# A change to a kernel

A Trainium2 kernel in raw Bass. Each change is traced through the code before it is run; then its result is given, and at the end why.

## The inputs

From the reference program:

~~~python
D_MODEL = 1024
BATCH = 1
SEQ = 256
DEPTH = 2
CHUNK = 64
Q_BLOCK = 128
P_DIM = 256
MLA_HEADS = 8
MLA_NOPE = 64
MLA_ROPE = 32
MLA_V = 64
Q_LORA = 256
KV_LORA = 256
ROPE_BASE = 10000.0
SB_HEADS = 8
SB_DIM = 64
FOX_HEADS = 16
FOX_DIM = 64
D_FF = ((-(-8 * D_MODEL // 3)) + 255) // 256 * 256
DEEPNORM_ALPHA = (2.0 * DEPTH) ** 0.25
DEEPNORM_BETA = (8.0 * DEPTH) ** -0.25
N_EVEN = (DEPTH + 1) // 2
N_ODD = DEPTH // 2
IN_A = Q_LORA + KV_LORA + MLA_ROPE
IN_B = 3 * SB_HEADS * SB_DIM
IN_C = 3 * FOX_HEADS * FOX_DIM + FOX_HEADS
MIX_A = MLA_HEADS * MLA_V + SB_HEADS * SB_DIM
MIX_C = FOX_HEADS * FOX_DIM
DEPTH_2 = 1
D_MIX = D_MODEL
RET_HEADS = 4
RET_DK = 128
RET_DV = 128
RET_CHUNK = 128
NSA_HEADS = 8
NSA_KV_GROUPS = 2
NSA_HPG = NSA_HEADS // NSA_KV_GROUPS
NSA_DH = 64
CMP_LEN = 32
CMP_STRIDE = 16
CMP_HID = 256
SEL_BLOCK = 64
SEL_TOPN = 16
WINDOW = 512
FORCED_SCORE = 1e9
ROPE_THETA = 10000.0
PEER_HEADS = 8
PEER_NKEYS = 128
PEER_TOPK = 16
PEER_DQ = 256
def setup_inputs(seed=0):
    out = dict(first_inputs(seed))
    for name, value in second_inputs(seed + 1).items():
        if name != "x":
            out[name + "_2"] = value
    return out
def setup_inputs(seed=0):
    import zlib
    import numpy as np
    out = dict(_drawn_inputs(seed))
    spreads = {}
    factors = {'a_q_norm': 8.0,
     'a_kv_norm': 8.0,
     'ple_b_gate': 8.0,
     'b_ada_2': 3.448,
     'g_norm_mix_2': 8.0,
     'pe_cmp_k_2': 8.0,
     'pe_cmp_v_2': 8.0,
     'w_cmp_k1_2': 3.569,
     'b_cmp_k1_2': 8.0,
     'w_cmp_k2_2': 3.546,
     'b_cmp_v1_2': 40.966,
     'g_norm_ffn_2': 7.647,
     'g_norm_final_2': 7.789}
    for name, (base, spread) in spreads.items():
        noise = np.random.default_rng([zlib.crc32(name.encode()), seed]).standard_normal(out[name].shape)
        drawn = base * np.exp(spread * noise) if base else spread * noise
        out[name] = __import__('jax').numpy.asarray(drawn.astype(out[name].dtype))
    for name, factor in factors.items():
        out[name] = (out[name] * factor).astype(out[name].dtype)
    return out
~~~

## The kernel

This version passes the check below. Parts that the changes do not touch are left out, as marked.

~~~python
from contextlib import ExitStack
import numpy as np
import concourse.bass as bass
from concourse import mybir
F32 = mybir.dt.float32
F32R = mybir.dt.float32r
U32 = mybir.dt.uint32
ALU = mybir.AluOpType
ACT = mybir.ActivationFunctionType
AX = mybir.AxisListType
ENG = mybir.EngineType
P = 128
S = 256
NT = S // P
D = 1024
KD = D // P
HALF = 512
# ... lines 18 to 20 left out
NH = 8
DH = 64
FOXH = 16
CHUNK = 64
NOPE, ROPE = 64, 32
QKD = NOPE + ROPE
# ... lines 27 to 41 left out
TINY = float(np.finfo(np.float32).tiny)
KEEP = {}
# ... lines 44 to 60 left out
class Lane:
    def __init__(self, nc, engine, name):
        self.e, self.sem, self.n, self.seen = engine, nc.alloc_semaphore(f"{name}_done"), 0, {}
    def did(self, instruction):
        instruction.then_inc(self.sem, 1)
        self.n += 1
        return (self.sem, self.n)
    def wait(self, *results):
        for r in results:
            if r is None:
                continue
            sem, value = r
            if self.seen.get(id(sem), 0) < value:
                self.e.wait_ge(sem, value)
                self.seen[id(sem)] = value
def build(nc, a, out):
# ... lines 77 to 79 left out
    T, C, V, G = pe.e, act.e, dve.e, pool.e
    lanes = (pe, act, dve, pool)
    base = ExitStack()
    def barrier(who=lanes):
        for lane in who:
            lane.wait(*[(o.sem, o.n) for o in lanes if o.n], used_to_now())
    def release():
        barrier((act, dve, pool))
    def sb(stack, name, shape, dt=F32):
        return stack.enter_context(nc.sbuf_tensor(name, shape, dt))
    def load(engine, dst, src, name):
        sem = nc.alloc_semaphore(f"ld_{name}")
        engine.dma_start(dst, src).then_inc(sem, 16)
        return (sem, 16)
    bank = [base.enter_context(nc.psum_tensor(f"bank{i}", [P, HALF], F32))[:, :] for i in range(8)]
# ... lines 95 to 97 left out
    xh = sb(base, "xh", [P, KD, S], F32R)
    xl = sb(base, "xl", [P, KD, S], F32R)
# ... lines 100 to 105 left out
    ident = keep[:, slice(*KEEP["ident"])]
    iota = keep[:, slice(*KEEP["iota"])]
    ones = keep[:, slice(*KEEP["ones"])]
    def vcol(name, k=0, n=1):
        return vec[:, VEC[name][0] + k:VEC[name][0] + k + n]
# ... lines 111 to 161 left out
        T.matmul(o, left[0], right[0], start=start, stop=False, skip_group_check=True)
        T.matmul(o, left[0], right[1], start=False, stop=False, skip_group_check=True)
        return T.matmul(o, left[1], right[0], start=False, stop=stop, skip_group_check=True)
    operand = {"ready": []}
# ... lines 166 to 168 left out
    def project(left, nk, dst, width=HALF, need=None, hold=False):
        per = PIECE // width
        for k0 in range(0, nk, per):
            def products(h, l, k0=k0):
                for kk in range(min(per, nk - k0)):
                    k = k0 + kk
                    if left[0] is xh:
                        need_x(k)
                    if need:
                        need(k)
                    for t in range(NT):
                        ts = slice(t * P, (t + 1) * P)
                        last = mm3(dst[t], (left[0][:, k, ts], left[1][:, k, ts]),
                                   (h[:, kk * width:(kk + 1) * width], l[:, kk * width:(kk + 1) * width]),
                                   k == 0, k == nk - 1)
                return last
            done = step(products, hold=hold and k0 + per >= nk)
        return done
    def feature_piece(dst, low=V):
        def products(h, l):
            for k in range(KD):
                need_x(k)
                last = mm3(dst, (h[:, k * P:(k + 1) * P], l[:, k * P:(k + 1) * P]),
                           (xh[:, k, :], xl[:, k, :]), k == 0, k == KD - 1)
            return last
        return step(products, low)
    ada = {"next": None, "turn": 0, "every": 2}
    def ada_step():
        n = ada["next"]
        ada["turn"] += 1
        if n is None or n > 6 * KD or not ada["every"] or ada["turn"] % ada["every"]:
            return
        if n < 6 * KD:
            act.wait(ada["done"][n - 2] if n >= 2 else None)
            C.dma_start(ada["tile"][n % 2][:, :], a["w_ada"][n]).then_inc(ada["sem"][n % 2], 16)
        if n >= 1:
            m = n - 1
            t = ada["tile"][m % 2]
            dve.wait((ada["sem"][m % 2], 16 * (m // 2 + 1)), ada["cond"])
            ada["done"].append(dve.did(V.tensor_tensor_reduce(
                out=t[:, :], in0=t[:, :], in1=ada["silu_c"][:, :], scale=1.0, scalar=0.0,
                op0=ALU.mult, op1=ALU.add, accum_out=mod[:, m:m + 1])))
        ada["next"] = n + 1
# ... lines 212 to 232 left out
    def split_banks(banks, turned, gain=None, bias=None, tmp=None):
# ... lines 234 to 254 left out
                operand["ready"].append(dve.did(V.tensor_tensor(xl[:, 2 * i:2 * i + 2, :], src, xh[:, 2 * i:2 * i + 2, :],
                                                                ALU.subtract)))
# ... lines 257 to 261 left out
    def name(s):
        uid[0] += 1
        return f"{s}_{uid[0]}"
# ... lines 265 to 273 left out
    def layer_norm_into_x(z, st, stats_done, g, b, rows, scope):
# ... lines 275 to 286 left out
        normed = []
# ... lines 288 to 292 left out
        turned = turn_tokens(z, bank[4:8], normed)
        lo = split_banks(bank[4:8], turned, lambda k: vcol(g, k), lambda k: vcol(b, k), tmp)
        pool.wait(*normed)
        G.wait_ge(*lo)
        for t in range(NT):
            m = pool.did(G.tensor_tensor(x[:, t, :], z[:, t, :], rows[0], ALU.mult))
            pool.wait(m)
            xd = pool.did(G.tensor_tensor(x[:, t, :], x[:, t, :], rows[1], ALU.add))
        return lo, xd
    def rope(dst, src, cos, sin, h, d, scope_tiles, ready, free=None):
        ta, tb = scope_tiles
        hd = d // 2
        cb = cos.unsqueeze(1).broadcast_to([P, h, d])
        s1 = sin[:, 0:hd].unsqueeze(1).broadcast_to([P, h, hd])
        s2 = sin[:, hd:d].unsqueeze(1).broadcast_to([P, h, hd])
        tav = ta[:, 0:h * d].rearrange("p (h d) -> p h d", h=h)
        tbv = tb[:, 0:h * d].rearrange("p (h d) -> p h d", h=h)
        dve.wait(*ready, free)
        V.tensor_tensor(tav, src, cb, ALU.mult)
        V.tensor_tensor(tbv[:, :, 0:hd], src[:, :, hd:d], s1, ALU.mult)
        m = dve.did(V.tensor_tensor(tbv[:, :, hd:d], src[:, :, 0:hd], s2, ALU.mult))
        pool.wait(m)
        return pool.did(G.tensor_tensor(dst, tav, tbv, ALU.add)), m
    def values(o_banks, col, dv, w, v):
        T.matmul(o_banks[0][:, col:col + dv], w[:, 0:P], v[0], start=True, stop=True, skip_group_check=True)
        T.matmul(o_banks[1][:, col:col + dv], w[:, P:2 * P], v[0], start=True, stop=False, skip_group_check=True)
        return T.matmul(o_banks[1][:, col:col + dv], w[:, 2 * P:3 * P], v[1], start=False, stop=True,
                        skip_group_check=True)
    def head_region(b, h):
        return b[(h % 2) * DH:(h % 2 + 1) * DH, (h // 2 % 2) * S:(h // 2 % 2 + 1) * S]
    def values_T(o, w, v, first=True, last=True):
        T.matmul(o, v[0], w[:, 0:S], start=first, stop=False, skip_group_check=True)
        return T.matmul(o[:, P:S], v[1], w[:, S:384], start=False, stop=last, skip_group_check=True)
    def new_operand():
        operand["ready"] = [None] * (KD // 2)
    def deliver(j, b, done):
        src = b[:, :].rearrange("p (a t) -> p a t", a=2)
        act.wait(done)
        hi = act.did(C.activation(xh[:, 2 * j:2 * j + 2, :], src, ACT.Copy))
# ... lines 332 to 416 stand in the diff
        sc = [sb(scope, f"{n}_s{i}", [P, 384]) for i in range(2)]
        pr = [sb(scope, f"{n}_p{i}", [P, 384]) for i in range(3)]
        pt = [sb(scope, f"{n}_t{i}", [P, 384]) for i in range(2)]
        nm = sb(scope, f"{n}_m", [P, len(units), NT])
        sums = sb(scope, f"{n}_sum", [P, len(units), NT])
        rec = sb(scope, f"{n}_rec", [P, len(units), NT])
        expd, normed, turned, moved, valued = {}, {}, {}, {}, {}
        for st in range(len(units) + 3):
            u = st
            if u < len(units):
                _, q, k, v, gate, _, _, ready = units[u]
                b = scores[u % 2]
                pe.wait(masked.get(u - 2), *ready())
                T.matmul(b[:, 0:P], q[:, 0:P], k[:, 0:P], start=True, stop=True, skip_group_check=True)
                scored = pe.did(T.matmul(b[:, P:3 * P], q[:, P:2 * P], k, start=True, stop=True,
                                         skip_group_check=True))
                dve.wait(scored, expd.get(u - 2))
                masked[u] = dve.did(V.scalar_tensor_tensor(sc[u % 2][:, :], b[:, 0:384], scale, mask,
                                                           ALU.mult, ALU.add))
                V.wait_ge(*masked[u])
                V.tensor_reduce(nm[:, u, 0:1], sc[u % 2][:, 0:P], AX.X, ALU.max, negate=True)
                mx = dve.did(V.tensor_reduce(nm[:, u, 1:2], sc[u % 2][:, P:384], AX.X, ALU.max, negate=True))
                act.wait(mx, turned.get(u - 3))
# ... lines 440 to 444 left out
            if 0 <= u < len(units):
                gate = units[u][4]
                V.wait_ge(*expd[u])
# ... lines 448 to 453 left out
                pool.wait(m, expd[u])
# ... lines 455 to 459 left out
            if 0 <= u < len(units):
                b = turns[u % 2]
                pe.wait(*normed[u], moved.get(u - 2))
# ... lines 463 to 465 left out
                lane = dve if u % 2 else act
                lane.wait(turned[u], valued.get(u - 2))
                if u % 2:
                    moved[u] = dve.did(V.tensor_copy(pt[u % 2][:, :], b[:, 0:384]))
                else:
                    moved[u] = act.did(C.activation(pt[u % 2][:, :], b[:, 0:384], ACT.Copy))
# ... lines 472 to 481 stand in the diff
                if h % 4 == 3 and last_of_head:
                    taken[h // 4] = give(h // 4, b, closing(h // 4) if closing else valued[u])
            fill(st)
        return scope
    def pair_turn(dst, src, ready, banks, scale=1.0):
        done = {}
        for j in range(len(src) // 2):
            b = banks[j % len(banks)]
            pe.wait(*ready, done.get(j - len(banks)))
            for kk in range(2):
                for t in range(NT):
                    s = src[2 * j + kk](t)
                    last = T.transpose(b[0:s.shape[1], kk * S + t * P:kk * S + (t + 1) * P], s, ident)
            tr = pe.did(last)
            rows = s.shape[1]
            act.wait(tr)
            done[j] = act.did(C.activation(dst[0:rows, 2 * j:2 * j + 2, :],
                                           b[0:rows, :].rearrange("p (a t) -> p a t", a=2), ACT.Copy,
                                           scale=scale))
        return done[len(src) // 2 - 1]
    early = ExitStack()
    con = sb(early, "con", [P, EARLY["_size"]])
    def cst(nm_, lo=0, n=None):
        b0, e0 = EARLY[nm_]
        return con[:, b0 + lo:(e0 if n is None else b0 + lo + n)]
    layers = ExitStack()
    rows = sb(layers, "rows", [P, 5, D])
    ada["tile"] = [sb(layers, f"ada{i}", [P, D]) for i in range(2)]
    ada["sem"] = [nc.alloc_semaphore(f"ada_landed{i}") for i in range(2)]
    ada["silu_c"] = sb(layers, "silu_c", [P, D])
# ... lines 512 to 515 left out
    for j in range(KD // 2):
        js = slice(2 * j, 2 * j + 2)
        act.wait(ld_xt[j])
        hi = act.did(C.activation(xh[:, js, :], xt_f[:, js, :], ACT.Copy))
        dve.wait(hi)
        operand["ready"].append(dve.did(V.tensor_tensor(xl[:, js, :], xt_f[:, js, :], xh[:, js, :], ALU.subtract)))
# ... lines 522 to 525 left out
    def load_behind(used, dst, src, nm_):
        G.wait_ge(s_used, used)
        return load(G, dst, src, nm_)
    ld_con = load_behind(1, con[:, :], a["early"], "early")
    ld_x = load_behind(3, x[:, :, :], a["x_tm"], "x_tm")
    later = {}
    def mixer_a():
        scope = ExitStack()
        sbv = sb(scope, "sb_v", [P, NT, HALF])
        va = sb(scope, "va", [P, NT, HALF])
        qT = sb(scope, "qa_T", [P, NH, S])
# ... lines 537 to 697 stand in the diff
        qT = sb(scope, "foxq_T", [P, FOXH, S])
        kT = sb(scope, "foxk_T", [P, FOXH, S])
        vv = sb(scope, "fox_v", [P, NT, D])
        fz = sb(scope, "fox_f", [FOXH, S])
        fa = sb(scope, "fox_a", [FOXH, S])
# ... lines 703 to 712 left out
        ab = act.did(C.activation(fa[:, :], fz[:, :], ACT.Abs))
        C.wait_ge(*ab)
        ex = act.did(C.activation(fe[:, :], fa[:, :], ACT.Exp, scale=-1.0))
        C.wait_ge(*ex)
        ln = act.did(C.activation(fe[:, :], fe[:, :], ACT.Ln, bias=1.0))
        V.wait_ge(*ln)
# ... lines 719 to 722 left out
        cum = dve.did(V.tensor_scalar(fcum[:, :], fcum[:, :], -float(DH ** 0.5), None, ALU.mult))
        G.wait_ge(*cum)
# ... lines 725 to 728 left out
        mixed, masked, split_mix = {}, {}, {}
        def two_k(dst, j, left, need, hold=False):
# ... lines 731 to 741 left out
        def give(j, b, done):
            src = b[:, :].rearrange("p (a t) -> p a t", a=2)
            C.wait_ge(*done)
            hi = act.did(C.activation(mh[:, 2 * j:2 * j + 2, :], src, ACT.Copy))
            V.wait_ge(*hi)
            return dve.did(V.tensor_tensor(ml[:, 2 * j:2 * j + 2, :], src, mh[:, 2 * j:2 * j + 2, :], ALU.subtract))
        def v_piece(g, j):
            b = bank[6:8]
            if j == 0:
                pe.wait(copied.get("k"), copied.get("q"))
# ... lines 752 to 756 left out
        def head_piece(kind, m):
            b, dst = (bank[6], qT) if kind == "q" else (bank[7], kT)
            pe.wait(copied.get(kind), copied.get(("v", 0)), copied.get(("v", 1)))
# ... lines 760 to 764 left out
        def out_piece(g, j):
# ... lines 766 to 768 left out
            if j == 0 and g == 1:
                pe.wait(masked[FOXH - 2], masked[FOXH - 1])
# ... lines 771 to 776 left out
        def fill(st):
            if st % 2 and st < 17:
                ada_step()
            if st == 0:
                head_piece("q", 2)
                head_piece("k", 2)
            elif st < 3:
                head_piece("qk"[st - 1], 3)
            elif st < 7:
                v_piece(1, st - 3)
                if st == 6:
                    head_piece("q", 4)
            elif st < 13:
                if st == 7:
                    head_piece("k", 4)
                    head_piece("q", 5)
                else:
                    head_piece("kq"[st % 2], (st + 3) // 2)
            elif st < 16:
                out_piece(0, st - 13)
            else:
                out_piece(1, st - 16)
        units = [(h, qT[0:DH + 1, h, :], kT[0:DH + 1, h, :], [vv[:, s, h * DH:(h + 1) * DH] for s in range(2)],
                  None, True, True,
                  lambda h=h: (copied["q", h], copied["k", h], qone, ld_cum)) for h in range(FOXH)]
        inner = softmax_stream(units, cst("causal"), DH ** -0.5, bank[0:2], bank[2:4], bank[4:6], split_mix, give,
                               masked, fill)
# ... lines 804 to 861 left out
        sums = [bank[6], bank[7], bank[1], bank[4]]
# ... lines 863 to 892 left out
        done = []
# ... lines 894 to 916 left out
        scope = ExitStack()
        st = sb(scope, f"stats_mix{layer}", [P, NT, 2, 6])
# ... lines 919 to 930 left out
        lo, xd = layer_norm_into_x(z, st, sd, f"ln1_g{layer}", f"ln1_b{layer}", (rows[:, 0, :], rows[:, 1, :]), scope)
        scope.close()
        ada["every"] = 2
        scope = ExitStack()
        st = sb(scope, f"stats{layer}", [P, NT, 2, 6])
        ple_operand = ple_load(scope, layer)
        sd = ffn(z, st, scope, layer, xd)
        lo, xd = layer_norm_into_x(z, st, sd, f"ln2_g{layer}", f"ln2_b{layer}", (rows[:, 2, :], rows[:, 3, :]), scope)
# ... lines 939 to 950 left out
        done = ple(scope, layer, layer == 1, ple_operand, xd)
# ... lines 952 to 954 left out
    def rms_operand(scope, which, x_done, banks, sq=None):
# ... lines 956 to 972 left out
        normed = [act.did(C.activation(sq[:, 0, :], x[:, 0, :], ACT.Copy, scale=rr[:, 0:1])),
                  dve.did(V.tensor_scalar(sq[:, 1, :], x[:, 1, :], rr[:, 1:2], None, ALU.mult))]
        turned = turn_tokens(sq, banks, normed)
# ... lines 976 to 997 left out
    scope = ExitStack()
    ga1_row = sb(scope, "ga1", [P, D])
    row_diag = sb(scope, "row_diag", [P, KD, P])
    inner = ExitStack()
# ... lines 1002 to 1007 left out
    kdup = {n: sb(inner, f"kdup_{n}", [P, NT, 2, 2, DH]) for n in ("kc", "vc", "ks", "kw")}
# ... lines 1009 to 1015 left out
    kT = {n: sb(inner, f"kT_{n}", [P, 2, S]) for n in kdup}
# ... lines 1017 to 1047 left out
    zr = act.did(C.activation(zrow[:, :], vblk[0:1, 0, 0:2, :].rearrange("p a d -> p (a d)"), ACT.Copy))
    read, added, turned_in = {}, {}, {}
    def quarter(b, left, k0, need, hold=False):
# ... lines 1051 to 1080 left out
    def rotated_quarter(n, b, h, d, kind, y, r, free=None):
        rope_quarter(n, b, h, d, kind, y)
        pool.wait(free)
        added[n] = added["last"] = pool.did(G.tensor_tensor(rot[r][:, :, :].rearrange("p t c -> p (t c)"), rtab[0][:, :],
                                                            rtab[1][:, :], ALU.add))
    def turn_quarter(n, r, b, dst, free):
        pe.wait(added[n], free)
        for kk in range(2):
# ... lines 1089 to 1162 left out
        last = T.transpose(bank[5][:, S + t * 32:S + t * 32 + 3 * NH], gt_f[:, t * P:(t + 1) * P], ident[0:3 * NH, 0:3 * NH])
# ... lines 1164 to 1168 left out
    split_mix, masked, cmp_in, copied, decayed = {}, {}, {}, {}, {}
    def give(j, b, done):
        src = b[:, :].rearrange("p (a t) -> p a t", a=2)
        C.wait_ge(*done)
        hi = act.did(C.activation(mh[:, 2 * j:2 * j + 2, :], src, ACT.Copy))
        V.wait_ge(*hi)
        split_mix[j] = dve.did(V.tensor_tensor(ml[:, 2 * j:2 * j + 2, :], src, mh[:, 2 * j:2 * j + 2, :], ALU.subtract))
        return split_mix[j]
# ... lines 1177 to 1220 left out
    def cmp_keys(b):
        pe.wait(cmp_in["hid", "kc"], ld_cmp2)
# ... lines 1223 to 1271 left out
    def cmp_turn(b):
        pe.wait(cmp_in["weights"], cmp_in["scores"])
        for j in range(2):
            for t in range(NT):
                last = T.transpose(b[:, j * S + t * P:j * S + (t + 1) * P],
                                   pc_[:, t, 4 * j:4 * j + 4, :].rearrange("p h c -> p (h c)"), ident)
        p_ = pe.did(last)
# ... lines 1279 to 1285 stand in the diff
        pe.wait(cmp_in["turned"], cmp_in["v"])
        for pair_ in range(2):
            last = T.matmul(bank[4][:, pair_ * S:(pair_ + 1) * S], vblk[:, g, 2 * pair_:2 * pair_ + 2, :].rearrange("p h d -> p (h d)"),
                            pcT[:, g, :], start=False, stop=pair_ == 1, skip_group_check=True)
        return pe.did(last)
    def ret_scores(h, b, free):
        pe.wait(turned_in["rq0"], turned_in["rq1"], turned_in["rk0"], turned_in["rk1"] if h >= 2 else None, free)
        T.matmul(b[:, 0:S], rkT[:, h, 0:P], rqT[:, h, :], start=True, stop=True, skip_group_check=True)
        decayed["scores", h] = pe.did(T.matmul(b[:, S:384], rkT[:, h, P:S], rqT[:, h, P:S], start=True, stop=True,
                                               skip_group_check=True))
# ... lines 1296 to 1305 left out
    def ret_stats():
# ... lines 1307 to 1317 left out
        G.wait_ge(*e)
# ... lines 1319 to 1335 left out
        for kk in range(2):
# ... lines 1337 to 1345 left out
    def out_piece(g, half, free=None, hold=False):
        pe.wait(free)
        return quarter(outs_of[g], (mh, ml), 4 * half, lambda k: pe.wait(split_mix[k // 2]), hold)
# ... lines 1349 to 1432 left out
    units = []
    for h in range(NH):
        rows_ = slice((h % 2) * DH, (h % 2 + 1) * DH)
        for branch, kn, vt in ((1, "ks", nvs), (2, "kw", nvw)):
            units.append((h, nqT[rows_, h // 2, :], kT[kn][rows_, h // 4, :],
                          [vt[:, s_, (h // 4) * DH:(h // 4 + 1) * DH] for s_ in range(2)],
                          gt[:, :, branch * NH + h], branch == 1, branch == 2,
# ... lines 1440 to 1446 stand in the diff
    for g in range(4):
        if g == 3:
            out_piece(3, 0)
        y = out_piece(g, 1, hold=g == 3)
        gs = slice(g * QC, (g + 1) * QC)
        V.wait_ge(*y)
# ... lines 1453 to 1456 left out
        xd = dve.did(V.tensor_tensor(x[:, :, gs], x[:, :, gs], resid[g % 2][:, :, :], ALU.add))
# ... lines 1458 to 1461 left out
    scope = ExitStack()
# ... lines 1463 to 1468 left out
    WA = sb(peer, "weighted", [P, NE, S])
# ... lines 1470 to 1493 left out
    moved, scored, copied = {}, {}, {}
    for st in range(2 * PH + 1):
        ph = st
        if ph < 2 * PH:
            b = bank[ph % 2]
            pe.wait(moved.get(ph - 2))
            if ph == 0:
                G.wait_ge(s_low, pos["q"] + AHEAD)
            y = feature_piece(b[:, 0:S], low=G)
            act.wait(y, scored.get(ph - 2))
# ... lines 1504 to 1507 left out
        pe.wait(moved[ph], ld_keys, copied.get(ph - 2))
# ... lines 1509 to 1512 left out
        scored[ph] = pe.did(last)
        act.wait(scored[ph], top.get(ph - 2))
# ... lines 1515 to 1530 left out
    def down(q, s, u, n, first=False):
# ... lines 1532 to 1553 left out
    TV = carve(NT, PH, TOPK)
# ... lines 1555 to 1580 left out
        s1 = dve.did(V.tensor_tensor(Wt[:, t, :, :], TV[:, t, :, :], TV[:, t, :, 0:1].broadcast_to([P, PH, TOPK]),
                                     ALU.subtract))
# ... lines 1583 to 1622 left out
    scope = ExitStack()
# ... lines 1624 to 1635 left out
    q1 = q0 + FIRST
# ... lines 1637 to 1661 left out
        lo = FIRST + g + 1
# ... lines 1663 to 1665 left out
        hi = FIRST + g + 1
        dst = WA[:, 0:hi, TB * g:TB * g + TB]
# ... lines 1668 to 1706 left out
    for lane in (act, dve):
# ... lines 1708 to 1794 left out
    for t in range(NT):
        for g in range(2):
# ... lines 1797 to 1800 left out
            xd = dve.did(V.tensor_tensor(x[:, t, gs], x[:, t, gs], y[:, t, gs], ALU.add))
# ... lines 1802 to 1849 left out
def two_tiles(w):
    k, n = w.shape
    return w.reshape(k // 256, 2, P, n // HALF, HALF).transpose(3, 0, 2, 1, 4).reshape(-1, P, PIECE)
# ... lines 1853 to 1856 left out
def eight_tiles(w):
    w = np.pad(w, ((0, 0), (0, -w.shape[1] % P)))
    return w.reshape(KD, P, -1, P).transpose(2, 1, 0, 3).reshape(-1, P, PIECE)
def between(a, b):
    return np.stack([a, b], 1).reshape(-1, P, PIECE)
# ... lines 1862 to 1865 left out
    return [eight_tiles(w[:, 3 * D:]), v[0], *heads(0), *heads(1), *heads(2), *heads(3), v[1],
            *heads(4), *heads(5), *heads(6), *heads(7), w_out[[0, 1, 2, 4, 5, 6, 3, 7]]]
def layouts(i):
    g = {k: np.asarray(v) for k, v in i.items()}
    a_in, c_in, w2_in = g["a_w_in"][0], g["c_w_in"][0], g["w_in_2"][0]
# ... lines 1871 to 1876 stand in the diff
    kv = w2_in[:, 2560:3328].reshape(D, 6, P)
# ... lines 1878 to 1886 stand in the diff
           eight_tiles(w2_in[:, 3328:]), quarters(w2_in[:, 0:512]),
           four_tiles(g["w_cmp_v1_2"][0]), four_tiles(g["w_cmp_k1_2"][0]), quarters(w2_in[:, 512:2048]),
           quarters(g["w_out_2"][0])[[0, 2, 4, 1, 3, 5, 6, 7]],
           eight_tiles(g["w_peer_q_2"][0]), experts]
    stream = np.concatenate(seq)
# ... lines 1892 to 1904 left out
    k2, v2 = g["w_cmp_k2_2"][0], g["w_cmp_v2_2"][0]
# ... lines 1906 to 1927 left out
~~~

## The check

Each version is built for the chip and then run in the instruction-level simulator with its race detector on. The run must end, and the outputs must be finite and agree with the reference within bounds. A version can fail by a data race, a semaphore race, a deadlock, NaN or inf, wrong values, a read of memory that it has not written, or a refusal by the build. The simulator fills memory that was never written with NaN and refuses most reads of bytes that still belong to an earlier tile.

## Change 1, to the kernel above

~~~diff
--- before.py
+++ after.py
@@ -332,85 +332,6 @@
         dve.wait(hi)
         operand["ready"][j] = dve.did(V.tensor_tensor(xl[:, 2 * j:2 * j + 2, :], src, xh[:, 2 * j:2 * j + 2, :],
                                                       ALU.subtract))
-    def softmax_heads(units, mask, scale, base, ready, opened_by=None):
-        n = name("sm")
-        scope = ExitStack()
-        sc = [sb(scope, f"{n}_s{i}", [P, 384]) for i in range(3)]
-        pr = [sb(scope, f"{n}_p{i}", [P, 384]) for i in range(4)]
-        pt = [sb(scope, f"{n}_t{i}", [P, 384]) for i in range(2)]
-        nm = sb(scope, f"{n}_m", [P, len(units), NT])
-        sums = sb(scope, f"{n}_sum", [P, len(units), NT])
-        rec = sb(scope, f"{n}_rec", [P, len(units), NT])
-        masked, expd, normed, turned, moved, valued = {}, {}, {}, {}, {}, {}
-        pe.wait(*ready)
-        for st in range(len(units) + 4):
-            ada_step()
-            if st == 3 and opened_by:
-                opened_by()
-            u = st
-            if u < len(units):
-                _, q, k, v, extra, gate, _, _ = units[u]
-                b = bank[u % 3]
-                pe.wait(masked.get(u - 3))
-                ex = extra is not None
-                T.matmul(b[:, 0:P], q[:, 0:P], k[:, 0:P], start=True, stop=not ex, skip_group_check=True)
-                if ex:
-                    T.matmul(b[:, 0:P], extra[0], extra[1][:, 0:P], start=False, stop=True, skip_group_check=True)
-                last = T.matmul(b[:, P:3 * P], q[:, P:2 * P], k, start=not ex, stop=not ex, skip_group_check=True)
-                if ex:
-                    last = T.matmul(b[:, P:3 * P], extra[0], extra[1], start=False, stop=True, skip_group_check=True)
-                scored = pe.did(last)
-                dve.wait(scored, expd.get(u - 3))
-                masked[u] = dve.did(V.scalar_tensor_tensor(sc[u % 3][:, :], b[:, 0:384], scale, mask,
-                                                           ALU.mult, ALU.add))
-                dve.wait(masked[u])
-                V.tensor_reduce(nm[:, u, 0:1], sc[u % 3][:, 0:P], AX.X, ALU.max, negate=True)
-                mx = dve.did(V.tensor_reduce(nm[:, u, 1:2], sc[u % 3][:, P:384], AX.X, ALU.max, negate=True))
-                act.wait(mx, turned.get(u - 4))
-                C.activation(pr[u % 4][:, 0:P], sc[u % 3][:, 0:P], ACT.Exp, bias=nm[:, u, 0:1],
-                             accum_out=sums[:, u, 0:1])
-                expd[u] = act.did(C.activation(pr[u % 4][:, P:384], sc[u % 3][:, P:384], ACT.Exp,
-                                               bias=nm[:, u, 1:2], accum_out=sums[:, u, 1:2]))
-            u = st - 1
-            if 0 <= u < len(units):
-                gate = units[u][5]
-                dve.wait(expd[u])
-                m = dve.did(V.tensor_scalar(rec[:, u, :], sums[:, u, :], TINY, None, ALU.max))
-                dve.wait(m)
-                m = dve.did(V.reciprocal(rec[:, u, :], rec[:, u, :]))
-                if gate is not None:
-                    dve.wait(m)
-                    m = dve.did(V.tensor_tensor(rec[:, u, :], rec[:, u, :], gate, ALU.mult))
-                pool.wait(m, expd[u])
-                dve.wait(m)
-                normed[u] = [
-                    dve.did(V.tensor_scalar(pr[u % 4][:, 0:P], pr[u % 4][:, 0:P], rec[:, u, 0:1], None, ALU.mult)),
-                    pool.did(G.tensor_scalar(pr[u % 4][:, P:384], pr[u % 4][:, P:384], rec[:, u, 1:2], None, ALU.mult))]
-            u = st - 3
-            if 0 <= u < len(units):
-                b = bank[3 + u % 2]
-                pe.wait(*normed[u], moved.get(u - 2))
-                for c in range(3):
-                    last = T.transpose(b[:, c * P:(c + 1) * P], pr[u % 4][:, c * P:(c + 1) * P], ident)
-                turned[u] = pe.did(last)
-                lane = dve if u % 2 else act
-                lane.wait(turned[u], valued.get(u - 2))
-                if u % 2:
-                    moved[u] = dve.did(V.tensor_copy(pt[u % 2][:, :], b[:, 0:384]))
-                else:
-                    moved[u] = act.did(C.activation(pt[u % 2][:, :], b[:, 0:384], ACT.Copy))
-            u = st - 4
-            if 0 <= u < len(units):
-                h, _, _, v, _, _, first, last_of_head = units[u]
-                b = bank[5 + h // 4 % 2]
-                pe.wait(moved[u])
-                if h % 4 == 0 and first and h >= 8:
-                    pe.wait(operand["ready"][base // 2 + h // 4 - 2])
-                valued[u] = pe.did(values_T(head_region(b, h), pt[u % 2], v, first and not opened_by, last_of_head))
-                if h % 4 == 3 and last_of_head:
-                    deliver(base // 2 + h // 4, b, valued[u])
-        release()
-        scope.close()
     def softmax_stream(units, mask, scale, scores, turns, outs, taken, give, masked, fill, opened=None, closing=None):
         n = name("ss")
         scope = ExitStack()
@@ -472,10 +393,10 @@
             u = st - 3
             if 0 <= u < len(units):
                 h, _, _, v, _, first, last_of_head, _ = units[u]
-                b = outs[h // 4 % 2]
+                b = outs[h // 4 % len(outs)]
                 T.wait_ge(*moved[u])
                 if h % 4 == 0 and first:
-                    pe.wait(taken.get(h // 4 - 2))
+                    pe.wait(taken.get(h // 4 - len(outs)))
                     if opened:
                         opened(h // 4)
                 valued[u] = pe.did(values_T(head_region(b, h), pt[u % 2], v, first and not opened, last_of_head))
@@ -537,161 +458,198 @@
         kT = sb(scope, "ka_T", [P, NH, S])
         sqT = sb(scope, "sbq_T", [P, NH // 2, S])
         skT = sb(scope, "sbk_T", [P, NH // 2, S])
+        lz = sb(scope, "sb_l", [P, NH, 384])
+        az = [sb(scope, f"sb_a{i}", [P, 384]) for i in range(2)]
+        wz = [sb(scope, f"sb_w{i}", [P, 384]) for i in range(2)]
         heads_scope, scope = scope, ExitStack()
-        cT = sb(scope, "c_t", [P, 4, S])
         ch = sb(scope, "c_h", [P, 4, S], F32R)
         cl = sb(scope, "c_l", [P, 4, S], F32R)
         cn = sb(scope, "c_n", [P, NT, HALF])
         ss = sb(scope, "c_ss", [P, 2 * NT])
         sv = sb(scope, "c_sv", [P, 2 * NT])
         sr = sb(scope, "c_sr", [P, 2 * NT])
-        sbq = sb(scope, "sb_q", [P, NT, HALF])
-        sbk = sb(scope, "sb_k", [P, NT, HALF])
         qa = sb(scope, "qa", [P, NT, NH, QKD])
         ka = sb(scope, "ka", [P, NT, NH, QKD])
+        cT = qa[:, :, :, :].rearrange("p t h d -> p (t h d)")[:, 0:4 * S].rearrange("p (k t) -> p k t", k=4)
         kr_f = sb(scope, "kr_f", [ROPE, S])
         kr_t = sb(scope, "kr_t", [P, NT, ROPE])
         rt = [sb(scope, f"rope_a{i}", [P, HALF]) for i in range(2)]
+        moved, absd, ex = {}, {}, {}
+        def sb_piece(kind, m, b, free):
+            pe.wait(free)
+            y = feature_piece(bank[b][:, 0:S])
+            C.wait_ge(*y)
+            dst, scale = (sqT, DH ** -0.5) if kind == "q" else (skT, 1.0)
+            moved[kind, m] = act.did(C.activation(dst[:, m, :], bank[b][:, 0:S], ACT.Copy, scale=scale))
+        def sb_scores(h, b, stop):
+            rs = slice((h % 2) * DH, (h % 2) * DH + DH)
+            T.matmul(b[:, 0:S], skT[rs, h // 2, 0:P], sqT[rs, h // 2, :], start=True, stop=stop, skip_group_check=True)
+            return pe.did(T.matmul(b[:, S:384], skT[rs, h // 2, P:S], sqT[rs, h // 2, P:S], start=False, stop=stop,
+                                   skip_group_check=True))
+        def sb_first(h, b, free):
+            pe.wait(moved["q", h // 2], moved["k", h // 2], free)
+            zd = sb_scores(h, bank[b], True)
+            C.wait_ge(*zd)
+            absd[h] = act.did(C.activation(az[h % 2][:, :], bank[b][:, 0:384], ACT.Abs))
+            C.wait_ge(*absd[h])
+            ex[h] = act.did(C.activation(lz[:, h, :], az[h % 2][:, :], ACT.Exp, scale=-1.0))
         y = project((xh, xl), KD, bank[0:2])
         for lane in lanes:
             lane.wait(ld_keep, ld_con, ld_vec, half_set)
-        act.wait(y)
+        C.wait_ge(*y)
         for t in range(NT):
             for c in range(2):
                 sq = act.did(C.activation(cn[:, t, c * 256:(c + 1) * 256], bank[t][:, c * 256:(c + 1) * 256],
                                           ACT.Square, accum_out=ss[:, 2 * t + c:2 * t + c + 1]))
-        dve.wait(sq)
+        V.wait_ge(*sq)
         e = dve.did(V.tensor_scalar(sv[:, :], ss[:, :], 1.0 / 256, 1e-6, ALU.mult, ALU.add))
         r = rsqrt(sr[:, :], sv[:, :], e)
-        later["c"] = load_behind(8, ada["silu_c"][:, :], a["c"].broadcast_to([P, D]), "c")
-        later["rows"] = load_behind(12, rows[:, :, :], a["rows0"].unsqueeze(0).broadcast_to([P, 5, D]), "rows0")
-        dve.wait(r)
+        V.wait_ge(*r)
         normed = []
         for t in range(NT):
             normed.append(dve.did(V.tensor_tensor(
                 cn[:, t, :].rearrange("p (c n) -> p c n", c=2), bank[t][:, :].rearrange("p (c n) -> p c n", c=2),
                 sr[:, 2 * t:2 * t + 2].unsqueeze(2).broadcast_to([P, 2, 256]), ALU.mult)))
         kr = feature_piece(bank[2][:, 0:S])
-        act.wait(kr)
+        C.wait_ge(*kr)
         krc = act.did(C.activation(kr_f[:, :], bank[2][0:ROPE, 0:S], ACT.Copy))
-        for dst, b in ((sbq, bank[4:6]), (sbk, bank[6:8]), (sbv, bank[4:6])):
-            if dst is sbv:
-                pe.wait(q_out)
-            y = project((xh, xl), KD, b)
-            act.wait(y)
-            for t in range(NT):
-                c = act.did(C.activation(dst[:, t, :], b[t][:, :], ACT.Copy))
-            if dst is sbq:
-                q_out = c
-                turned = []
-                for j in range(2):
-                    pe.wait(*normed)
-                    for kk in range(2):
-                        for t in range(NT):
-                            k = 2 * j + kk
-                            last = T.transpose(bank[j][:, kk * S + t * P:kk * S + (t + 1) * P],
-                                               cn[:, t, k * P:(k + 1) * P], ident)
-                    turned.append(pe.did(last))
-                for k in range(4):
-                    dve.wait(turned[k // 2])
-                    g = dve.did(V.tensor_scalar(cT[:, k, :], bank[k // 2][:, (k % 2) * S:(k % 2 + 1) * S],
-                                                vcol("qkv_norm", k), None, ALU.mult))
-                act.wait(g)
-                h = act.did(C.activation(ch[:, :, :], cT[:, :, :], ACT.Copy))
-                dve.wait(h)
-                lo = dve.did(V.tensor_tensor(cl[:, :, :], cT[:, :, :], ch[:, :, :], ALU.subtract))
-        sb_done = c
+        sb_piece("q", 0, 5, None)
+        sb_piece("k", 0, 6, None)
+        turned = []
+        pe.wait(*normed)
+        for j in range(2):
+            for kk in range(2):
+                for t in range(NT):
+                    k = 2 * j + kk
+                    last = T.transpose(bank[3 + j][:, kk * S + t * P:kk * S + (t + 1) * P], cn[:, t, k * P:(k + 1) * P], ident)
+            turned.append(pe.did(last))
+        for k in range(4):
+            dve.wait(turned[k // 2])
+            g = dve.did(V.tensor_scalar(cT[:, k, :], bank[3 + k // 2][:, (k % 2) * S:(k % 2 + 1) * S],
+                                        vcol("qkv_norm", k), None, ALU.mult))
+        C.wait_ge(*g)
+        hi = act.did(C.activation(ch[:, :, :], cT, ACT.Copy))
+        V.wait_ge(*hi)
+        c_in = dve.did(V.tensor_tensor(cl[:, :, :], cT, ch[:, :, :], ALU.subtract))
         pe.wait(krc)
         for t in range(NT):
-            last = T.transpose(bank[3][:, t * ROPE:(t + 1) * ROPE], kr_f[:, t * P:(t + 1) * P], ident[0:ROPE, 0:ROPE])
+            last = T.transpose(bank[2][:, S + t * ROPE:S + (t + 1) * ROPE], kr_f[:, t * P:(t + 1) * P], ident[0:ROPE, 0:ROPE])
         tk = pe.did(last)
-        rd = None
-        for t in range(NT):
-            rd, _ = rope(kr_t[:, t:t + 1, :], bank[3][:, t * ROPE:(t + 1) * ROPE].rearrange("p (h d) -> p h d", h=1),
-                         cst("cos_a", t * ROPE, ROPE), cst("sin_a", t * ROPE, ROPE), 1, ROPE, rt, [tk], rd)
+        sb_piece("q", 1, 7, None)
+        rd, kr_read = None, None
+        for t in range(NT):
+            rd, kr_read = rope(kr_t[:, t:t + 1, :],
+                               bank[2][:, S + t * ROPE:S + (t + 1) * ROPE].rearrange("p (h d) -> p h d", h=1),
+                               cst("cos_a", t * ROPE, ROPE), cst("sin_a", t * ROPE, ROPE), 1, ROPE, rt, [tk], rd)
         pool.wait(rd)
         for t in range(NT):
             kc = pool.did(G.tensor_copy(ka[:, t, :, NOPE:QKD], kr_t[:, t:t + 1, :].broadcast_to([P, NH, ROPE])))
-        pe.wait(lo)
+        later["c"] = load_behind(8, ada["silu_c"][:, :], a["c"].broadcast_to([P, D]), "c")
+        sb_piece("k", 1, 5, moved["q", 0])
+        pe.wait(c_in)
         y = project((ch[:, 0:2, :], cl[:, 0:2, :]), 2, bank[0:2])
-        act.wait(y)
+        act.wait(y, c_in)
         for t in range(NT):
             qn = act.did(C.activation(qa[:, t, :, 0:NOPE], bank[t][:, :].rearrange("p (h d) -> p h d", h=NH), ACT.Copy))
-        pe.wait(sb_done)
-        y = project((ch[:, 0:2, :], cl[:, 0:2, :]), 2, [bank[4][:, 0:256], bank[5][:, 0:256]], 256)
-        for t in range(NT):
-            rd, _ = rope(qa[:, t, :, NOPE:QKD], bank[4 + t][:, 0:256].rearrange("p (h d) -> p h d", h=NH),
-                         cst("cos_a", t * ROPE, ROPE), cst("sin_a", t * ROPE, ROPE), NH, ROPE, rt, [y], rd)
-        pe.wait(sb_done, (act.sem, act.n))
-        y = project((ch[:, 2:4, :], cl[:, 2:4, :]), 2, bank[6:8])
-        act.wait(y)
-        for t in range(NT):
-            kn = act.did(C.activation(ka[:, t, :, 0:NOPE], bank[6 + t][:, :].rearrange("p (h d) -> p h d", h=NH), ACT.Copy))
-        pe.wait(qn)
-        y = project((ch[:, 2:4, :], cl[:, 2:4, :]), 2, bank[0:2])
-        act.wait(y)
-        for t in range(NT):
-            vn = act.did(C.activation(va[:, t, :], bank[t][:, :], ACT.Copy))
-        barrier()
-        q1 = pair_turn(qT, [lambda t, h=h: qa[:, t, h, :] for h in range(NH)], [], bank[0:2])
-        k1 = pair_turn(kT, [lambda t, h=h: ka[:, t, h, :] for h in range(NH)], [], bank[2:4])
-        q2 = pair_turn(sqT, [lambda t, m=m: sbq[:, t, m * P:(m + 1) * P] for m in range(4)], [], bank[4:6], DH ** -0.5)
-        k2 = pair_turn(skT, [lambda t, m=m: sbk[:, t, m * P:(m + 1) * P] for m in range(4)], [], bank[6:8])
-        barrier()
+        pe.wait(moved["k", 0], kr_read)
+        y = project((ch[:, 0:2, :], cl[:, 0:2, :]), 2, [bank[2][:, 0:256], bank[6][:, 0:256]], 256)
+        for t, b in ((0, 2), (1, 6)):
+            qr, q_read = rope(qa[:, t, :, NOPE:QKD], bank[b][:, 0:256].rearrange("p (h d) -> p h d", h=NH),
+                              cst("cos_a", t * ROPE, ROPE), cst("sin_a", t * ROPE, ROPE), NH, ROPE, rt, [y], kc if t == 0 else qr)
+        later["rows"] = load_behind(12, rows[:, :, :], a["rows0"].unsqueeze(0).broadcast_to([P, 5, D]), "rows0")
+        y = project((ch[:, 2:4, :], cl[:, 2:4, :]), 2, bank[3:5])
+        C.wait_ge(*y)
+        for t in range(NT):
+            kn = act.did(C.activation(ka[:, t, :, 0:NOPE], bank[3 + t][:, :].rearrange("p (h d) -> p h d", h=NH), ACT.Copy))
+        pe.wait(moved["q", 1], qn)
+        y = project((ch[:, 2:4, :], cl[:, 2:4, :]), 2, [bank[7][:, :], bank[0][:, :]])
+        C.wait_ge(*y)
+        for t, b in ((0, 7), (1, 0)):
+            vn = act.did(C.activation(va[:, t, :], bank[b][:, :], ACT.Copy))
+        sb_first(0, 5, moved["k", 1])
+        sb_piece("q", 2, 2, q_read)
+        sb_first(1, 1, qn)
+        sb_piece("k", 2, 6, q_read)
+        sb_first(2, 5, ex[0])
+        pe.wait(qr, qn)
+        q1 = pair_turn(qT[:, 0:4, :], [lambda t, h=h: qa[:, t, h, :] for h in range(0, 4)], [vn], [bank[7], bank[0]])
+        sb_piece("q", 3, 3, kn)
+        sb_first(3, 1, ex[1])
+        q2 = pair_turn(qT[:, 4:8, :], [lambda t, h=h: qa[:, t, h, :] for h in range(4, 8)], [q1], [bank[7], bank[0]])
+        sb_piece("k", 3, 4, kn)
+        sb_first(4, 5, ex[2])
+        pe.wait(kc, kn)
+        k1 = pair_turn(kT[:, 0:4, :], [lambda t, h=h: ka[:, t, h, :] for h in range(0, 4)], [q2], [bank[7], bank[0]])
+        sb_first(5, 1, ex[3])
+        pe.wait(moved["q", 2], moved["k", 2])
+        y = project((xh, xl), KD, [bank[2][:, :], bank[6][:, :]])
+        sb_first(6, 5, ex[4])
+        sb_first(7, 1, ex[5])
+        k2 = pair_turn(kT[:, 4:8, :], [lambda t, h=h: ka[:, t, h, :] for h in range(4, 8)], [k1], [bank[7], bank[0]])
+        C.wait_ge(*y)
+        for t, b in ((0, 2), (1, 6)):
+            sv_in = act.did(C.activation(sbv[:, t, :], bank[b][:, :], ACT.Copy))
+        for h0 in range(0, NH, 2):
+            act.wait(ex[h0 + 1])
+            ln = act.did(C.activation(lz[:, h0:h0 + 2, :], lz[:, h0:h0 + 2, :], ACT.Ln, bias=1.0))
+        release()
         scope.close()
-        scope = ExitStack()
         ada["next"] = 0
-        ada["every"] = 2
+        ada["every"] = 1
         act.wait(later["c"])
         ada["cond"] = act.did(C.activation(ada["silu_c"][:, :], ada["silu_c"][:, :], ACT.Silu))
         new_operand()
-        softmax_heads([(h, qT[0:QKD, h, :], kT[0:QKD, h, :], [va[:, s, h * DH:(h + 1) * DH] for s in range(2)],
-                        None, None, True, True) for h in range(NH)], cst("chunked"), QKD ** -0.5, 0, [q1, k1])
-        az = sb(scope, "sb_a", [P, NH, 384])
-        lz = sb(scope, "sb_l", [P, NH, 384])
-        wz = [sb(scope, f"sb_w{i}", [P, 384]) for i in range(2)]
-        spz, cum, left, valued, ex, ln = {}, {}, {}, {}, {}, {}
-        pe.wait((act.sem, act.n), (dve.sem, dve.n), (pool.sem, pool.n))
-        for h in range(NH):
-            b = bank[h]
-            rs = slice((h % 2) * DH, (h % 2) * DH + DH)
-            T.matmul(b[:, 0:S], skT[rs, h // 2, 0:P], sqT[rs, h // 2, :], start=True, stop=False,
-                     skip_group_check=True)
-            zd = pe.did(T.matmul(b[:, S:384], skT[rs, h // 2, P:S], sqT[rs, h // 2, P:S], start=False,
-                                 stop=False, skip_group_check=True))
-            act.wait(zd)
-            ab = act.did(C.activation(az[:, h, :], b[:, 0:384], ACT.Abs))
-            act.wait(ab)
-            ex[h] = act.did(C.activation(lz[:, h, :], az[:, h, :], ACT.Exp, scale=-1.0))
-        for h0 in range(0, NH, 2):
-            act.wait(ex[h0 + 1])
-            ln[h0] = ln[h0 + 1] = act.did(C.activation(lz[:, h0:h0 + 2, :], lz[:, h0:h0 + 2, :], ACT.Ln, bias=1.0))
-        for st in range(NH + 1):
-            h = st
-            if h < NH:
-                dve.wait(ln[h])
-                s1 = dve.did(V.scalar_tensor_tensor(az[:, h, :], bank[h][:, 0:384], 0.0, lz[:, h, :], ALU.max, ALU.add))
-                dve.wait(s1)
-                spz[h] = dve.did(V.tensor_tensor(lz[:, h, :], az[:, h, :], cst("past_neg"), ALU.mult))
-                b = bank[h]
-                pe.wait(spz[h])
-                T.matmul(b[:, 0:384], cst("suffix"), lz[:, h, :], start=False, stop=False, skip_group_check=True)
-                cum[h] = pe.did(T.matmul(b[:, P:S], ones, lz[:, h, S:384], start=False, stop=True,
-                                      skip_group_check=True))
-            h = st - 1
-            if h >= 0:
-                dve.wait(cum[h])
-                left[h] = dve.did(V.scalar_tensor_tensor(az[:, h, :], bank[h][:, 0:384], 0.0, cst("past_add"),
-                                                         ALU.min, ALU.add))
-                act.wait(left[h], valued.get(h - 2))
-                used = act.did(C.activation(wz[h % 2][:, :], az[:, h, :], ACT.Exp))
-                pe.wait(used)
-                valued[h] = pe.did(values_T(head_region(bank[h // 4 * 4], h), wz[h % 2],
-                                            [sbv[:, s, h * DH:(h + 1) * DH] for s in range(2)]))
-                if h % 4 == 3:
-                    deliver(2 + h // 4, bank[h // 4 * 4], valued[h])
+        mixed, masked, scored, spz, cum, left, weighed, valued = {}, {}, {}, {}, {}, {}, {}, {}
+        zb = [bank[5], bank[6]]
+        def give(j, b, done):
+            deliver(j, b, done)
+            return operand["ready"][j]
+        def sb_softplus(h):
+            V.wait_ge(*scored[h])
+            dve.wait(ln)
+            s1 = dve.did(V.scalar_tensor_tensor(az[h % 2][:, :], zb[h % 2][:, 0:384], 0.0, lz[:, h, :], ALU.max, ALU.add))
+            V.wait_ge(*s1)
+            spz[h] = dve.did(V.tensor_tensor(lz[:, h, :], az[h % 2][:, :], cst("past_neg"), ALU.mult))
+        def sb_sums(h):
+            b = zb[h % 2]
+            T.wait_ge(*spz[h])
+            T.matmul(b[:, 0:384], cst("suffix"), lz[:, h, :], start=False, stop=False, skip_group_check=True)
+            cum[h] = pe.did(T.matmul(b[:, P:S], ones, lz[:, h, S:384], start=False, stop=True, skip_group_check=True))
+        def sb_left(h):
+            V.wait_ge(*cum[h])
+            dve.wait(weighed.get(h - 2))
+            left[h] = dve.did(V.scalar_tensor_tensor(az[h % 2][:, :], zb[h % 2][:, 0:384], 0.0, cst("past_add"),
+                                                     ALU.min, ALU.add))
+            C.wait_ge(*left[h])
+            act.wait(valued.get(h - 2))
+            weighed[h] = act.did(C.activation(wz[h % 2][:, :], az[h % 2][:, :], ACT.Exp))
+        def sb_values(h):
+            T.wait_ge(*weighed[h])
+            if h % 4 == 0:
+                pe.wait(operand["ready"][2 + h // 4 - 1] if h else sv_in)
+            valued[h] = pe.did(values_T(head_region(bank[7], h), wz[h % 2],
+                                        [sbv[:, s, h * DH:(h + 1) * DH] for s in range(2)]))
+            if h % 4 == 3:
+                deliver(2 + h // 4, bank[7], valued[h])
+        def fill(st):
+            ada_step()
+            if st < NH:
+                pe.wait(left.get(st - 2))
+                scored[st] = sb_scores(st, zb[st % 2], False)
+            if 0 <= st - 1 < NH:
+                sb_sums(st - 1)
+            if 0 <= st - 2 < NH:
+                sb_values(st - 2)
+            if st < NH:
+                sb_softplus(st)
+            if 0 <= st - 1 < NH:
+                sb_left(st - 1)
+        units = [(h, qT[0:QKD, h, :], kT[0:QKD, h, :], [va[:, s, h * DH:(h + 1) * DH] for s in range(2)],
+                  None, True, True, lambda: (q2, k2)) for h in range(NH)]
+        pe.wait(vn, k2, sv_in)
+        inner = softmax_stream(units, cst("chunked"), QKD ** -0.5, bank[0:2], bank[2:4], [bank[4]], mixed, give, masked, fill)
         release()
-        scope.close()
+        inner.close()
         heads_scope.close()
     def mixer_c(z, st):
         scope = ExitStack()
@@ -1279,7 +1237,7 @@
         C.wait_ge(*p_)
         cmp_in["turned"] = act.did(C.activation(pcT[:, :, :], b[:, :].rearrange("p (a t) -> p a t", a=2), ACT.Copy))
     def opened(g):
-        pe.wait(split_mix.get(1 + g), zr)
+        pe.wait(zr)
         T.matmul(bank[4][:, :], zrow[:, :], xh[0:1, 0:2, :].rearrange("p a t -> p (a t)"), start=True, stop=False,
                  skip_group_check=True)
     def closing(g):
@@ -1440,7 +1398,7 @@
                           lambda: (turned_in["ks"], turned_in["kw"])))
     pe.wait(turned_in["nq0"], turned_in["nq1"], vs_in, vw_in, read["kw"], turned_in["vc"], turned_in["kc"])
     dve.wait(gd)
-    stream_scope = softmax_stream(units, cst("causal"), DH ** -0.5, bank[0:2], bank[2:4], [bank[4], bank[4]], {},
+    stream_scope = softmax_stream(units, cst("causal"), DH ** -0.5, bank[0:2], bank[2:4], [bank[4]], {},
                                   lambda g, b, done: give(2 + g, b, done), masked, fill, opened, closing)
     resid = [sb(stream_scope, f"gated_mix{i}", [P, NT, QC]) for i in range(2)]
     pe.wait(masked[14], masked[15])
@@ -1871,6 +1829,8 @@
     uq = g["a_w_uq"][0].reshape(256, NH, QKD)
     ukv = g["a_w_ukv"][0].reshape(256, NH, 128)
     uq_rope = np.pad(uq[:, :, NOPE:].reshape(2, P, 256).transpose(1, 0, 2).reshape(1, P, HALF), ((0, 0), (0, 0), (0, HALF)))
+    stick = [between(eight_tiles(a_in[:, 544 + m * P:544 + (m + 1) * P]), eight_tiles(a_in[:, 1056 + m * P:1056 + (m + 1) * P]))
+             for m in range(4)]
     def ffn(l):
         return [between(eight_tiles(g["ffn_w1"][l]), eight_tiles(g["ffn_w3"][l])), two_tiles(g["ffn_w2"][l]),
                 two_tiles(g["ple_w_gate"][l]), two_tiles(g["ple_w_proj"][l])]
@@ -1878,9 +1838,10 @@
     down = g["peer_down_2"][0].reshape(NE, NE, KD, P).transpose(1, 3, 2, 0).reshape(NE, P, PIECE)
     up = g["peer_up_2"][0].reshape(NE, NE, D).transpose(1, 0, 2)
     experts = np.concatenate([down[:LEAD], between(down[LEAD:], up[:NE - LEAD]), up[NE - LEAD:]])
-    seq = [two_tiles(a_in[:, :512]), eight_tiles(a_in[:, 512:544]), two_tiles(a_in[:, 544:]),
+    seq = [two_tiles(a_in[:, :512]), eight_tiles(a_in[:, 512:544]), *stick[0:2],
            two_tiles(uq[:, :, :NOPE].reshape(256, 512)), uq_rope,
            two_tiles(ukv[:, :, :NOPE].reshape(256, 512)), two_tiles(ukv[:, :, NOPE:].reshape(256, 512)),
+           *stick[2:4], two_tiles(a_in[:, 1568:]),
            two_tiles(g["a_w_out"][0]), *ffn(0),
            *fox(c_in, two_tiles(g["c_w_out"][0])), *ffn(1),
            quarters(w2_in[:, 2048:2560]), *[four_tiles(kv[:, pair].reshape(D, 256)) for pair in ([0, 2], [1, 3], [4, 5])],
~~~

### Trace

Step 1. Hunks in order.
- `softmax_heads` is removed with its own waits and `release()`.
- `softmax_stream`: `outs[h // 4 % len(outs)]` and `taken.get(h // 4 - len(outs))` replace the fixed 2.
- `mixer_a`: `lz` [P,8,384], `az` x2 and `wz` x2 move to the outer scope. `cT` becomes a view of `qa`, and `sbq`/`sbk` disappear. Banks 0-7 are reassigned. New helpers are `sb_piece`, `sb_scores`, `sb_first`, `give`, `sb_softplus`, `sb_sums`, `sb_left`, `sb_values` and a `fill`.
- `opened(g)` loses `split_mix.get(1 + g)`, and the last stream gets `[bank[4]]`.
- Host: `stick` is added and the weight sequence is reordered.

Step 2. Does the weight order match consumption? The code takes the 512-wide projection, kr, q0, k0, q1, k1, uq nope, uq rope, ukv keys, ukv values, q2, k2, q3, k3, then v. The host gives `two_tiles(:512)`, `eight_tiles(512:544)`, `*stick[0:2]`, uq, uq_rope, two ukv, `*stick[2:4]`, `two_tiles(1568:)`. `between` interleaves one q piece with one k piece. They match.

Step 3. Is the alias `cT` = `qa` safe? `ch` is read from it on ACT (`hi`). DVE waits for `hi` and makes `c_in`. ACT writes `qa` only after `act.wait(y, c_in)`. The Pool rope writes follow a DVE multiply that comes after `c_in`. Closed.

Step 4. PSUM in the preparation phase.
- Bank 2: kr is copied out before the transposes (`pe.wait(krc)`), and the rope read is covered by `kr_read`. The rope projection's read is covered by `q_read` before `sb_piece("q", 2, 2, q_read)`.
- Bank 5: q0, then k1 behind `moved["q", 0]`, then score 0 behind `moved["k", 1]`, then scores 2, 4 and 6 behind `ex[0]`, `ex[2]`, `ex[4]`.
- Bank 1: behind `qn`, then `ex[1]`, `ex[3]`, `ex[5]`.
- Banks 7/0: behind `moved["q", 1], qn`, then `[vn]`, `[q1]`, `[q2]`, `[k1]`.
- Banks 3/4: q3 and k3 behind `kn`.
- Banks 2/6: the v projection behind `moved["q", 2], moved["k", 2]`.
- `pe.wait(vn, k2, sv_in)` comes last, and `sv_in` is later on ACT than the Abs of heads 6 and 7.
No uncovered bank is seen.

Step 5. Pool loads: `later["rows"]` waits for use 12. Counting 4+1+2+2 pieces plus uq, rope and ukv keys, piece 12 is the ukv key projection. PE needs nothing later from Pool to reach it, so there is no cycle. The `rt` buffers are freed by `kc`, then `qr`.

Step 6. The stream with one output bank: `taken[0]` is the result of `give`, which returns `operand["ready"][0]`, and head 4 waits for it. Bank 7 has `operand["ready"][2]` for head 4 and `sv_in` for head 0. Both entries are filled before they are looked up (deliver in fill(5), values of head 4 in fill(6)). Closed.

Step 7. `fill`, banks and issue order. fill(0): scored[0], softplus(0). fill(1): scored[1], sums(0), softplus(1), left(0), weighed[0]. fill(2): PE waits left[0], scored[2], sums(1), values(0), then softplus(2), left(1). Each wait names something issued earlier, so no deadlock appears. The Z bank for head 2 is bank 5, free after left[0]. `wz` is guarded by `valued.get(h - 2)`. The scores' second matmul with `start=False` meets bits cleared by the first one's start, and the PSUM page of the Trainium skill says it then overwrites. `lz` is private to each head.

Step 8. `az` has two slots. Can head h's write meet head h-2's read? The ACT read is in `sb_left(0)`: `weighed[0] = act.did(C.activation(wz[0], az[0], ACT.Exp))`, issued at the end of fill(1). The next write of az[0] is `s1` in `sb_softplus(2)`: DVE writes `az[h % 2]` after `V.wait_ge(*scored[2])` and `dve.wait(ln)`.
- `scored[2]` is behind `pe.wait(left.get(0))`. left[0] is the DVE write that the Exp waits for, so it does not show that the Exp has finished.
- `T.wait_ge(*weighed[0])` stands in `sb_values(0)`, on PE after scored[2] has been issued. It does not precede scored[2].
- `dve.wait(weighed.get(h - 2))` stands in `sb_left(2)`, run in fill(3), after softplus(2) has already overwritten az[0].

Step 9. Does an indirect edge exist in step 2 of the stream, before fill(2)? An ACT result issued after weighed[0] would have to reach DVE or PE.
- masked[2] waits for expd[0]; the normalisation waits for expd[1]. Both are issued on ACT before fill(1) ends, thus before weighed[0].
- expd[2] is issued after weighed[0], but DVE waits for it only in step 3.
- The copy of unit 0's transposes (by the turn stage, whose index line is left out) is awaited by PE at `T.wait_ge(*moved[u])` with u = st-3, in step 3.
- `taken` and `deliver` do not run in step 2.
- `ada_step` in fill(2): DVE waits for the DMA of tile 1, issued on ACT at the start of fill(1), before weighed[0]. The new DMA is not awaited.
Lines 448-459 are partly left out. They form the normalisation of unit st-1, and the shown waits there name `expd[u]`. Nothing printed closes the edge.

Step 10. Middle and last trips. Head 5: softplus(5) in fill(5) against weighed[3], issued in fill(4); same shape. Head 7: weighed[5] from fill(6) against softplus(7) in fill(7). A deliver inside a step gives DVE a wait on a later ACT result, `dve.wait(hi)`, and closes only the heads where it falls. Heads 2 and 3 have none. Two engines touch the same SBUF bytes, one writing, with no ordering: a write-after-read race. Many DVE instructions lie between them, so the values may well be right, but the race detector looks at order.

Step 11. `opened`: for g=1, `taken[0]` is `split_mix[2]`, the same wait as before. For g=0 `split_mix.get(1)` is gone from the code; it gave no wait there, since entry 1 is set only by a later `give`. Whether retention used bank 4 before step 3 is in left-out lines; undecided.

Step 12. Space: the preparation scope grows by 18432 - 12288 = 6144 bytes per partition. The total cannot be formed. The old second phase held 27648 bytes in `az`, `lz` and `wz`, so pressure there falls.

Step 13. Weighing: the `az` slot race is present on every schedule as a missing order and is met in `mixer_a`, before the `opened` question. Values, deadlock and build show no fault. The forecast is that the race detector reports DVE's write of `sb_a0` in `sb_softplus(2)` against ACT's Exp read for head 0.

Verdict before the run: it fails with a data race (chance of passing: 13 in 100).

### Result

The version failed with a data race.

~~~text
RaceCondition: Single-core race (core 0)
WRITE(sb_a0) without proper synchronization with prior op READ(sb_a0) which is Activation instruction #92, but this WRITE is only synchronized with Activation instructions through #90.
Prior Instruction I-919 : ACT Activation wait:S[dve_done]>=30 out=[dt.float32@sb_w0_set:[[384, 128], [1, 384]]] in=[dt.float32@sb_a0_set:[[384, 128], [1, 384]], 0, 1, 0] func=ActivationFunctionType.Exp  update:S[act_done]++1
Current Instruction I-961 : DVE TensorScalarPtr wait:S[pe_done]>=27 out=[dt.float32@sb_a0_set:[[384, 128], [1, 384]]] in=[dt.float32@bank5_set:[[512, 128], [1, 384]], 0, dt.float32@sb_l_set+768:[[3072, 128], [1, 384]]] op0=AluOpType.max reverse0=False op1=AluOpType.add reverse1=False apply_transpose=False is_tensor_scalar_addr=False is_scalar_tensor_tensor=True is_tensor_tensor_scan=False negate_second_output=False  update:S[dve_done]++1
~~~

## Trying a fix

Step 8 found this fault. `sb_a0` is `az[0]`; ACT's read #92 is `weighed[0]`, writing `sb_w0`. DVE's write I-961 is `s1` of head 2, because `sb_l_set+768` is 2 x 384, and it is ordered only through #90. The write must wait for `weighed[h - 2]` itself.

~~~diff
--- before.py
+++ after.py
@@ -607,5 +607,5 @@
         def sb_softplus(h):
             V.wait_ge(*scored[h])
-            dve.wait(ln)
+            dve.wait(ln, weighed.get(h - 2))
             s1 = dve.did(V.scalar_tensor_tensor(az[h % 2][:, :], zb[h % 2][:, 0:384], 0.0, lz[:, h, :], ALU.max, ALU.add))
             V.wait_ge(*s1)
~~~

For heads 2 to 7 the wait puts `s1` behind the Exp that last read its slot. `weighed[h - 2]` is issued in fill(h - 1) and needs only `left[h - 2]` and `valued[h - 4]`, both issued earlier, so no cycle arises. No space changes. The main risk is a fault hidden later: the users of bank 4 at `opened(0)` are partly left out. That leaves a moderate risk. Chance of passing: 82 in 100.

The patched version passed the check.

The pass confirms that `dve.wait(ln, weighed.get(h - 2))` cures the race without a deadlock, and that no later fault was hidden, including the one feared in `opened(0)`; the patched version was not run on a chip. The try said that the write must wait for `weighed[h - 2]` itself; that is stricter than the rule, since a DVE wait on the result of any later ACT activation before the write orders it too, as `deliver` does for head 5. The patch leaves `dve.wait(weighed.get(h - 2))` in `sb_left` redundant. The printed code shows no other place to mend.

## Why change 1 failed

The rule that decides the case is in the overview page of the Trainium skill: engines order only through semaphores, and unsynchronised access to the same memory is a real hazard. A chip could therefore be harmed too, though timing may often hide it. Before the change these lines were protected by space: the maximum went into `az[:, h, :]`, a private slice per head.

The trace in hindsight. The forecast was right, by the right cause: Steps 8 and 9 decided it.

Step 10 is false for head 5, "same shape": in fill(5), `sb_values(3)` calls `deliver` before `sb_softplus(5)`, and its `dve.wait(hi)` names an ACT result later than `weighed[3]`.

Step 12 is false in "pressure there falls": `lz`, `az` and `wz` take 18432 bytes and the stream's seven 384-wide tiles 10752, so 29184 before small tiles, against the old 27648.

Step 9 rested partly on left-out normalisation lines; the message confirms that they add no order. Step 11 was left open on unseen lines. The patched version keeps `opened` as change 1 made it and passed, so the check accepts `opened` in that form.

To carry over. When per-head scratch shrinks to rotating slots, find the first write of each reuse and check that it is ordered behind the old slot's last reader, by a wait for that reader or through a result that itself follows the reader. A wait that stands only before a later write comes too late.
